# A change to a kernel

A Trainium2 kernel in Tile. Each change is traced through the code before it is run; then its result is given, and at the end why.

## The inputs

From the reference program:

~~~python
D_MODEL = 4096
BATCH = 1
SEQ = 256
DEPTH = 2
N_MEM = 256
REC_WIDTH = 3 * D_MODEL // 4
XA_HEADS = 4
XA_HEAD_DIM = D_MODEL // (4 * XA_HEADS)
XA_WIDTH = XA_HEADS * XA_HEAD_DIM
IN_WIDTH = 2 * REC_WIDTH + 2 * XA_WIDTH
MIX_WIDTH = REC_WIDTH + XA_WIDTH
S5_GROUP = 16
S5_GROUPS = REC_WIDTH // S5_GROUP
S5_STATE = 64
S5_DT_MIN = 1e-3
S5_DT_MAX = 1e-1
LRU_BLOCK = 256
LRU_BLOCKS = REC_WIDTH // LRU_BLOCK
LRU_C = 8.0
CONV_W = 4
N_MIXERS = 2
N_A = (DEPTH + 1) // 2
N_B = DEPTH // 2
EPS = 1e-6
kernel_name = 'hybrid_s5_rglru_memxattn_sandwich'
~~~

The reference program's inputs, by name, type and shape:

~~~text
x: float32 [1, 256, 4096]
mem: float32 [1, 256, 4096]
w_in: float32 [2, 4096, 8192]
w_kv: float32 [2, 4096, 2048]
w_out: float32 [2, 4096, 4096]
pre_norm: float32 [2, 4096]
post_norm: float32 [2, 4096]
mem_norm: float32 [2, 4096]
s5_lam_re: float32 [1, 192, 64]
s5_lam_im: float32 [1, 192, 64]
s5_log_step: float32 [1, 192]
s5_b_re: float32 [1, 192, 64, 16]
s5_b_im: float32 [1, 192, 64, 16]
s5_c_re: float32 [1, 192, 16, 64]
s5_c_im: float32 [1, 192, 16, 64]
s5_d: float32 [1, 3072]
s5_w_glu: float32 [1, 3072, 3072]
s5_b_glu: float32 [1, 3072]
lru_conv_w: float32 [1, 4, 3072]
lru_conv_b: float32 [1, 3072]
lru_w_a: float32 [1, 12, 256, 256]
lru_b_a: float32 [1, 12, 256]
lru_w_x: float32 [1, 12, 256, 256]
lru_b_x: float32 [1, 12, 256]
lru_lam: float32 [1, 3072]
~~~

## The kernel

This version passes the check below. Parts that the changes do not touch are left out, as marked.

~~~python
from collections import deque
from contextlib import ExitStack
import numpy as np
import concourse.bass as bass
import concourse.tile as tile
from concourse import mybir
from concourse._compat import with_exitstack
from concourse.masks import make_identity
F32 = mybir.dt.float32
F32R = mybir.dt.float32r
I32 = mybir.dt.int32
AF = mybir.ActivationFunctionType
ALU = mybir.AluOpType
PSUM = bass.MemoryType.PSUM
DRAM = bass.MemoryType.DRAM
D = 4096
T = 256
E = 3072
XA = 1024
EPS = 1e-6
KD = D // 128
KE = E // 128
KX = XA // 128
NT = 96
BT = 48
TH = T // 2
MAGIC = 12582912.0
SM = {}
# ... lines 29 to 33 left out
SM_W = _o
def size(ap):
    n = 1
    for s in ap.shape[1:]:
        n *= s
    return n
class Trunk:
    def __init__(self, ctx, tc, I, out):
        self.tc, self.nc, self.I, self.out = tc, tc.nc, I, out
# ... lines 43 to 47 left out
        self.step = -6
        self.side = deque()
        self.steps = []
        self.done = set()
        self.fine = False
        self.late = 0
    def _dve(self, c):
        self.dve_t += c
    def tt(self, out, a, b, op):
        self._dve(1.04 * size(out) + 70)
        self.nc.vector.tensor_tensor(out=out, in0=a, in1=b, op=op)
    def add(self, out, a, b):
        self.tt(out, a, b, ALU.add)
    def sub(self, out, a, b):
        self.tt(out, a, b, ALU.subtract)
    def mul(self, out, a, b):
        self.tt(out, a, b, ALU.mult)
    def stt(self, out, a, s, b, op0, op1):
        self._dve(1.04 * size(out) + 130)
        self.nc.vector.scalar_tensor_tensor(out=out, in0=a, scalar=s, in1=b, op0=op0, op1=op1)
    def ts(self, out, a, s1, op0, s2=None, op1=None):
        self._dve(0.55 * size(out) + 70)
        if op1 is None:
            self.nc.vector.tensor_scalar(out=out, in0=a, scalar1=s1, scalar2=None, op0=op0)
        else:
            self.nc.vector.tensor_scalar(out=out, in0=a, scalar1=s1, scalar2=s2, op0=op0, op1=op1)
    def vcopy(self, out, a):
        self._dve(0.7 * size(out) + 70)
        self.nc.vector.tensor_copy(out=out, in_=a)
    def recip(self, out, a):
        self._dve(7 * size(out) + 70)
        self.nc.vector.reciprocal(out=out, in_=a)
    def act(self, out, a, f=AF.Identity, **kw):
        self.act_t += 0.86 * size(out) + 110
        self.nc.scalar.activation(out=out, in_=a, func=f, **kw)
    def acopy(self, out, a):
        self.act_t += 0.86 * size(out) + 110
        self.nc.scalar.copy(out=out, in_=a)
    def mm(self, out, lhsT, rhs, start, stop, cost):
        self.pe_t += cost
        self.nc.tensor.matmul(out, lhsT=lhsT, rhs=rhs, start=start, stop=stop)
    def dma(self, out, in_):
        out, in_ = (a.bitcast(F32) if a.dtype == F32R else a for a in (out, in_))
        self.nc.sync.dma_start(out=out, in_=in_)
    def fill(self):
        if self.pieces:
            self.pieces.popleft()()
    def at(self, k, fn):
        self.due.setdefault(max(k, self.step + self.late), deque()).append(fn)
    def hook(self, i, fn):
        self.hooks.setdefault(i, []).append(fn)
    def setup(self):
        tc, ctx = self.tc, self.ctx
        P = lambda name, bufs, **kw: ctx.enter_context(tc.tile_pool(name=name, bufs=bufs, **kw))
        self.cpool = P("const", 1)
        self.wraw = P("wraw", 3)
# ... lines 104 to 106 left out
        self.ev = P("ev", 3)
        self.stp = P("st", 2)
# ... lines 109 to 111 left out
        self.pm = self.ps_m.tile([128, 2, T], F32, name="pm")
        self.dram = P("dram", 1, space=DRAM)
        dt = lambda n, s, d=F32: self.dram.tile(s, d, name=n, tag=n)
        self.uF = dt("uF", [KE, 128, T])
        self.uHL = dt("uHL", [2, E, T])
        self.gF = dt("gF", [KE, 128, T])
        self.gHL = dt("gHL", [2, KE, 128, T])
        self.sil = dt("sil", [KE, 128, T])
        self.hs = dt("hs", [KE, 128, T])
        self.og = dt("og", [KD, 128, T])
        self.h1 = dt("h1", [KD, 128, T])
        self.qd = [dt(f"qd{i}", [KX, 128, T]) for i in range(2)]
        self.sq = [dt(f"sqd{i}", [KX, 128, T]) for i in range(2)]
        self.kd = [dt(f"kd{i}", [KX, 128, T]) for i in range(2)]
        self.vd = [dt(f"vd{i}", [2, 128, XA]) for i in range(2)]
        c = self.cpool
        self.sm = c.tile([128, SM_W], F32, name="sm")
        self.ones = c.tile([128, 128], F32, name="ones")
        self.ident = c.tile([128, 128], F32, name="ident")
        self.n4sp = c.tile([128, KE], F32, name="n4sp")
        self.acc = c.tile([128, 2, T], F32, name="acc")
        self.rbx = c.tile([128, T], F32, name="rbx")
        self.rbm = c.tile([128, T], F32, name="rbm")
        self.colm = c.tile([128, 2], F32, name="colm")
        self.nc.vector.memset(self.ones, 1.0)
        make_identity(self.nc, self.ident)
    def small(self, name, i, n=1):
        o, w = SM[name]
        return self.sm[:, o + i:o + i + n]
    def acc_square(self, src, first):
        sq = self.stp.tile([128, 2, T], F32, name="sq", tag="sq", bufs=1)
        self.act(sq, src, AF.Square)
        if first:
            self.vcopy(self.acc, sq)
        else:
            self.add(self.acc, self.acc, sq)
    def rstd(self, rb, col, when, then=None):
        nc = self.nc
        st = {}
        def s0():
            ps = self.pm[:, 0, :]
            st["ps"] = ps
            for n in range(2):
                for j in range(2):
                    self.mm(ps[:, n:n + 1], self.acc[:, j, n * 128:n * 128 + 128], self.ones[:, 0:1],
                            j == 0, j == 1, 100)
        def s1():
            v = self.stp.tile([128, 8], F32, name="nv", tag="nv", bufs=2)
            st["v"] = v
            self.ts(v[:, 0:2], st["ps"][:, 0:2], 1.0 / D, ALU.mult, EPS, ALU.add)
            self.act(v[:, 2:4], v[:, 0:2], AF.Sqrt)
            self.act_t += 2700
        def s2():
            v = st["v"]
            self.recip(v[:, 4:6], v[:, 2:4])
            self.mul(v[:, 6:8], v[:, 4:6], v[:, 4:6])
            self.mul(v[:, 6:8], v[:, 6:8], v[:, 0:2])
            self.ts(v[:, 6:8], v[:, 6:8], -0.5, ALU.mult, 1.5, ALU.add)
            self.mul(col, v[:, 4:6], v[:, 6:8])
            dg = self.ev.tile([128, T], F32, name="dg", tag="e1")
            st["dg"] = dg
            for n in range(2):
                self.ts(dg[:, n * 128:n * 128 + 128], self.ident, col[:, n:n + 1], ALU.mult)
        def s3():
            ps = self.pm[:, 0, :]
            st["ps2"] = ps
            for n in range(2):
                self.mm(ps[:, n * 128:n * 128 + 128], self.ones, st["dg"][:, n * 128:n * 128 + 128],
                        True, True, 220)
        def s4():
            self.vcopy(rb, st["ps2"])
            if then is not None:
                then()
        for i, f in zip((1, 2, 3, 5, 6), (s0, s1, s2, s3, s4)):
            self.at(when + i, f)
    def prep(self, src, gain, layer, dst, ks, square=False, last=False, rb=None, col=None):
        st = self.stp.tile([128, 2, T], F32, name="st", tag="st")
        for j, k in enumerate(ks):
            self.dma(st[:, j, :], src[k])
        def go():
            for j, k in enumerate(ks):
                g = self.small(gain, layer * KD + k)
                self.act(dst[:, 0, k, :], st[:, j, :], AF.Identity, scale=g)
                self.stt(dst[:, 1, k, :], st[:, j, :], g, dst[:, 0, k, :].bitcast(F32), ALU.mult, ALU.subtract)
            if square:
                self.acc_square(st, ks[0] == 0)
                if last:
                    self.rstd(rb, col, self.step + 1)
        return go
    def prep_phase(self, start, src, gain, layer, dst, square=False, rb=None, col=None, spacing=1):
        def load(c):
            if c >= KD // 2:
                return
            f = self.prep(src, gain, layer, dst(), (2 * c, 2 * c + 1), square, c == KD // 2 - 1, rb, col)
            def go():
                f()
                load(c + 2)
            self.hook(start + int(c * spacing), go)
        self.hook(start - 3, lambda: load(0))
        self.hook(start - 2, lambda: load(1))
    def add_phase(self, w, nm, ks, operand, evac, mc=4, kc=2, vproj=False, ready=lambda kg: True, m0=0):
        nkg = len(ks) // kc
        for mg in range(nm // mc):
            grp = {}
            for kg in range(nkg):
                self.steps.append(dict(w=w, idx=mg * nkg + kg, mg=mg, kg=kg, nkg=nkg, grp=grp, mc=mc, kc=kc,
                                       ks=ks[kg * kc:kg * kc + kc], operand=operand, evac=evac, v=vproj, m0=m0,
                                       ready=(lambda mg=mg, kg=kg: mg > 0 or ready(kg))))
    def load_w(self, i):
        if not 0 <= i < len(self.steps):
            return
        s = self.steps[i]
        raw = self.wraw.tile([128, 1024], F32, name="raw", tag="raw")
        self.dma(raw, s["w"][s["idx"]])
        s["raw"] = raw
    def split_w(self, i):
        if not 0 <= i < len(self.steps):
            return
        s = self.steps[i]
        raw = s.pop("raw")
        s["hi"], s["lo"] = [], []
        for h in range(2):
            hi = self.whi.tile([128, 512], F32R, name="hi", tag="hi")
            lo = self.wlo.tile([128, 512], F32R, name="lo", tag="lo")
            s["hi"].append(hi)
            s["lo"].append(lo)
            self.acopy(hi, raw[:, h * 512:h * 512 + 512])
            np_ = 2 if self.fine else 1
            for j in range(np_):
                def piece(j=j, h=h, hi=hi, lo=lo, n=512 // np_):
                    c = slice(j * n, j * n + n)
                    r = slice(h * 512 + j * n, h * 512 + j * n + n)
                    self.sub(lo[:, c], raw[:, r], hi[:, c].bitcast(F32))
                self.pieces.append(piece)
    def mm_step(self, i):
        s = self.steps[i]
        if "custom" in s:
            s["custom"](s)
            return
        hi, lo = s["hi"], s["lo"]
        X = s["operand"]()
        grp, mc, kc = s["grp"], s["mc"], s["kc"]
        if s["kg"] == 0:
            if s["v"]:
                grp["acc"] = [self.ps_acc.tile([128, 512], F32, name="acc", tag="acc") for _ in range(2)]
            else:
                grp["acc"] = [self.ps_acc.tile([128, 2, T], F32, name="acc", tag="acc") for _ in range(mc // 2)]
        for kk, k in enumerate(s["ks"]):
            first = s["kg"] == 0 and kk == 0
            last = s["kg"] == s["nkg"] - 1 and kk == kc - 1
            xh, xl = X[:, 0, k, :], X[:, 1, k, :]
            if s["v"]:
                wh, wl = hi[kk], lo[kk]
                for n in range(2):
                    a = grp["acc"][n]
                    r = slice(n * 128, n * 128 + 128)
                    self.mm(a, xh[:, r], wh, first, False, 217)
                    self.mm(a, xl[:, r], wh, False, False, 217)
                    self.mm(a, xh[:, r], wl, False, last, 217)
            else:
                for m in range(mc):
                    a = grp["acc"][m // 2][:, m % 2, :]
                    h, c = (kk * mc + m) // 4, (kk * mc + m) % 4 * 128
                    wh, wl = hi[h][:, c:c + 128], lo[h][:, c:c + 128]
                    self.mm(a, wh, xh, first and m % 2 == 0, False, 109)
                    self.mm(a, wh, xl, False, False, 109)
                    self.mm(a, wl, xh, False, last and m % 2 == 1, 109)
        if s["kg"] == s["nkg"] - 1:
            acc = grp["acc"]
            if s["v"]:
                for n in range(2):
                    self.at(self.step + 1 + (0 if s["m0"] else 2 * n), lambda n=n: s["evac"](s["m0"] + s["mg"], n, acc[n]))
            else:
                for m in range(mc):
                    self.at(self.step + 1 + (max(0, m - 1) if mc != 4 else m), lambda m=m: s["evac"](s["m0"] + s["mg"] * mc + m, acc[m // 2][:, m % 2, :]))
        del s["hi"], s["lo"]
    def run_side(self):
        while self.side and self.dve_t < self.pe_t and self.act_t < self.pe_t:
            self.late = 1
            try:
                if next(self.side[0]) == "wait":
                    return
            except StopIteration:
                self.side.popleft()
            finally:
                self.late = 0
    def run(self):
        n = len(self.steps)
        i = -5
        while i < n or self.due or self.side:
            self.step += 1
            for f in self.hooks.pop(i, ()):
                f()
            q = self.due.pop(self.step, None)
            while q:
                q.popleft()()
                self.fill()
                if not q:
                    q = self.due.pop(self.step, None)
            if not 0 <= i < n or self.steps[i]["ready"]():
                if 0 <= i < n:
                    self.mm_step(i)
                self.split_w(i + 2)
                i += 1
                w = i + 4
            else:
                self.pe_t += 2616
                w = -1
            self.dve_t = max(self.dve_t, self.pe_t - 3000)
            self.act_t = max(self.act_t, self.pe_t - 3000)
            self.run_side()
            while self.pieces:
                self.fill()
            self.load_w(w)
    def e(self, tag, dt=F32):
        return self.ev.tile([128, T], dt, name=tag, tag=tag)
    def ev_u0(self, m, ps):
        u, uh, ul = self.e("e1"), self.e("e2", F32R), self.e("e3", F32R)
        self.mul(u, ps, self.rbx)
        self.acopy(uh, u)
        def b():
            self.sub(ul, u, uh.bitcast(F32))
        def c():
            self.dma(self.uF[m], u)
            self.dma(self.uHL[0, m * 128:m * 128 + 128], uh)
            self.dma(self.uHL[1, m * 128:m * 128 + 128], ul)
            self.done.add(("u", m))
        self.at(self.step + 1, b)
        self.at(self.step + 2, c)
    def ev_silu(self, dst):
        def f(m, ps):
            g, sg, o = self.e("e1"), self.e("e2"), self.e("e3")
            self.mul(g, ps, self.rbx)
            self.act(sg, g, AF.Sigmoid)
            self.at(self.step + 1, lambda: self.mul(o, g, sg))
            self.at(self.step + 2, lambda: self.dma(dst[m], o))
        return f
    def ev_row(self, dst, rb):
        def f(m, ps):
            o = self.e("e1")
            self.mul(o, ps, rb)
            self.at(self.step + 2, lambda: self.dma(dst[m], o))
        return f
    def ev_v(self, dst, tag="sq"):
        def f(half, n, ps):
            o = self.stp.tile([128, 2, T], F32, name=tag, tag=tag, bufs=1 if tag == "sq" else 2).rearrange("p a b -> p (a b)")
            self.act(o, ps, AF.Identity, scale=self.colm[:, n:n + 1])
            self.dma(dst[n, :, half * 512:half * 512 + 512], o)
        return f
    def put_mixed(self, X, k, y):
        self.acopy(X[:, 0, k, :], y)
        self.at(self.step + 1, lambda: self.sub(X[:, 1, k, :], y, X[:, 0, k, :].bitcast(F32)))
    def ev_glu(self, m, ps):
        st = self.stp.tile([128, 2, T], F32, name="st", tag="st")
        self.dma(st[:, 0, :], self.gF[m])
        self.dma(st[:, 1, :], self.sil[m])
        sg, y = self.e("e1"), self.e("e2")
        self.act(sg, ps, AF.Sigmoid, bias=self.small("bglu", m))
        def b():
            self.mul(y, sg, st[:, 0, :])
            self.mul(y, y, st[:, 1, :])
            self.put_mixed(self.B, m, y)
        self.at(self.step + 1, b)
    def ev_out0(self, m, ps):
        o = self.e("e1")
        self.act(o, ps, AF.Identity, scale=self.small("post", m))
        sq = self.e("e2")
        self.act(sq, ps, AF.Square)
        def b():
            if m < 2:
                self.vcopy(self.acc[:, m, :], sq)
            else:
                self.add(self.acc[:, m % 2, :], self.acc[:, m % 2, :], sq)
            if m == KD - 1:
                self.rstd(self.rbx, self.colm2, self.step + 1, then=self.boundary)
                self.boundary_begin()
                self.boundary_load(0)
                self.boundary_load(1)
        self.at(self.step + 1, b)
        self.at(self.step + 2, lambda: self.dma(self.og[m], o))
    def boundary_begin(self):
        self.bdctx = ExitStack()
        self.bd = self.bdctx.enter_context(self.tc.tile_pool(name="bd", bufs=3))
        self.bdl = {}
    def boundary_load(self, c):
        if c >= KD // 2:
            return
        o = self.bd.tile([128, 2, T], F32, name="bo", tag="bo", bufs=2)
        x = self.bd.tile([128, 2, T], F32, name="bx", tag="bx", bufs=2)
        for j in range(2):
            self.dma(o[:, j, :], self.og[2 * c + j])
            self.dma(x[:, j, :], self.I["x"][2 * c + j])
        self.bdl[c] = (o, x)
    def boundary(self):
        self.B = self.big.tile([128, 2, KD, T], F32R, name="Bhn", tag="B")
        rb = self.rbx.unsqueeze(1).to_broadcast([128, 2, T])
        for c in range(KD // 2):
            r = {}
            def f0(c=c, r=r):
                o, x = self.bdl.pop(c)
                h = self.bd.tile([128, 2, T], F32, name="bh", tag="bh", bufs=3)
                r["h"] = h
                self.mul(h, o, rb)
                self.fill()
                self.add(h, h, x)
                self.boundary_load(c + 2)
            def f1(c=c, r=r):
                for j in range(2):
                    k = 2 * c + j
                    self.act(self.B[:, 0, k, :], r["h"][:, j, :], AF.Identity, scale=self.small("pre", KD + k))
                r["sq"] = self.bd.tile([128, 2, T], F32, name="bs", tag="bs", bufs=1)
                self.act(r["sq"], r["h"], AF.Square)
            def f2(c=c, r=r):
                h = r["h"]
                for j in range(2):
                    k = 2 * c + j
                    self.stt(self.B[:, 1, k, :], h[:, j, :], self.small("pre", KD + k),
                             self.B[:, 0, k, :].bitcast(F32), ALU.mult, ALU.subtract)
                if c == 0:
                    self.vcopy(self.acc, r["sq"])
                else:
                    self.add(self.acc, self.acc, r["sq"])
                for j in range(2):
                    self.dma(self.h1[2 * c + j], h[:, j, :])
                if c == KD // 2 - 1:
                    self.rstd(self.rbx2, self.colm2, self.step + 1, then=self.set_rb)
            w = self.step + 1 + 7 * c // 4
            self.at(w, f0)
            self.at(w + 1, f1)
            self.at(w + 2, f2)
    def set_rb(self):
        self.rbx = self.rbx2
        self.bdctx.close()
        self.lru_begin()
    def ev_g1(self, m, ps):
        st = self.stp.tile([128, 2, T], F32, name="st", tag="st")
        self.dma(st[:, 0, :], self.hs[m])
        g, sg = self.e("e1"), self.e("e2")
        self.mul(g, ps, self.rbx)
        self.act(sg, g, AF.Sigmoid)
        def b():
            self.mul(g, g, sg)
            self.mul(g, g, st[:, 0, :])
            self.put_mixed(self.A, m, g)
        self.at(self.step + 1, b)
    def ev_out1(self, m, ps):
        if m == 0:
            self.fin = self.big.tile([128, 2, KD, T], F32, name="Bfin", tag="B")
        o = self.fin[:, 0, m, :]
        self.act(o, ps, AF.Identity, scale=self.small("post", KD + m))
        sq = self.e("e2")
        self.act(sq, ps, AF.Square)
        self.dma(self.fin[:, 1, m, :], self.h1[m])
        def b():
            if m < 2:
                self.vcopy(self.acc[:, m, :], sq)
            else:
                self.add(self.acc[:, m % 2, :], self.acc[:, m % 2, :], sq)
            if m == KD - 1:
                self.rstd(self.rbm, self.colm2, self.step + 1, then=self.final)
        self.at(self.step + 1, b)
    def final(self):
        for c in range(KD // 4):
            k = slice(4 * c, 4 * c + 4)
            rb = self.rbm.unsqueeze(1).to_broadcast([128, 4, T])
            o = self.fin[:, 0, k, :]
            self.mul(o, o, rb)
            self.add(o, o, self.fin[:, 1, k, :])
            self.dma(self.out[k].rearrange("k p t -> p k t"), o)
    def poly(self, p, x, cs):
        self.ts(p, x, cs[0], ALU.mult, cs[1], ALU.add)
        for c in cs[2:]:
            self.mul(p, p, x)
            self.ts(p, p, c, ALU.add)
# ... lines 486 to 560 left out
    def s5(self):
        I, at = self.I, self.at
        es = ExitStack()
        sp = es.enter_context(self.tc.tile_pool(name="s5", bufs=2))
        X0 = self.big.tile([128, 16384], F32, name="Bs5", tag="B")
        XN = BT * 2 * (TH + 1)
        X = X0[:, 0:XN].rearrange("p (n c t) -> p n c t", n=BT, c=2)
        tail = lambda o, n: X0[:, XN + o:XN + o + n]
        cf = sp.tile([128, 7 * NT], F32, name="cf", bufs=1)
        ar, ai, nai, kr, nki, k2r, nk2i = (cf[:, i * NT:(i + 1) * NT] for i in range(7))
        A2 = sp.tile([128, NT, 2, 2], F32, name="A2", bufs=1)
# ... lines 572 to 576 left out
        self.dma(th, I["s5l"][:, 2, :])
        yield "wait"
        yield "wait"
        self.ts(lr, lr, -1e-4, ALU.min)
        yield from self.exp_gen(dt, th, tmp[0:4] + [ki])
# ... lines 582 to 617 left out
        self.mul(t0, ar, ai)
        self.ts(A2[:, :, 0, 1], t0, 2.0, ALU.mult)
        self.ts(A2[:, :, 1, 0], t0, -2.0, ALU.mult)
        self.nc.gpsimd.memset(X[:, :, :, 0:1], 0.0)
        d0s = [sp.tile([128, 128], F32, name=f"d0{i}", tag=f"d0{i}", bufs=1) for i in range(2)]
        for t in d0s:
            self.nc.gpsimd.memset(t, 0.0)
        yield
        st = {}
        def load_h(i):
            if i >= NT // 2 or ("h", i) in st:
                return
            braw = tail(2560 + 512 * (i % 2), 512)
            self.dma(braw, I["s5b"][i])
            stack = sp.tile([128, 2, T], F32R, name="stack", tag="stack")
            src = self.uHL[:, i * 64:i * 64 + 64, :].rearrange("s (j c) t -> s c j t", j=2)
            for s in range(4):
                self.dma(stack[32 * s:32 * s + 32], src[s % 2])
            st["h", i] = [braw, stack, None]
        def split_h(i):
            if i >= NT // 2 or ("h", i) not in st or st["h", i][2] is not None:
                return
            s = st["h", i]
            b = sp.tile([128, 512], F32R, name="bhl", tag="bhl")
            s[2] = b
            self.acopy(b, s[0])
            at(self.step + 1, lambda: self.sub(b[64:128], s[0][64:128], b[64:128].bitcast(F32)))
        def ptmp(n):
            o = 1536 + 512 * (n % 2)
            return (tail(o, 256).rearrange("p (c t) -> p c t", c=2),
                    tail(o + 256, 256).rearrange("p (c t) -> p c t", c=2))
        def x_mm(blk, n):
            i = blk * BT + n
            ps = self.ps_x.tile([128, 2, T], F32, name="psx", tag="x")
            s = st["h", i // 2]
            for c in range(2):
                o = (i % 2) * 256 + c * 128
                self.mm(ps[:, c, :], s[2][:, o:o + 128], s[1][:, i % 2, :], True, True, 109)
            st["x", n] = ps.rearrange("p c (t e) -> p c e t", e=2)
            if i % 2 == 1:
                del st["h", i // 2]
        def x_act(blk, n):
            i = blk * BT + n
            ps = st["x", n]
            p1, p2 = ptmp(n)
            self.act(p1, ps[:, :, 0, :], AF.Identity, scale=ar[:, i:i + 1])
            self.act(p2[:, 0, :], ps[:, 1, 0, :], AF.Identity, scale=nai[:, i:i + 1])
            self.act(p2[:, 1, :], ps[:, 0, 0, :], AF.Identity, scale=ai[:, i:i + 1])
        def x_dve(blk, n):
            ps = st.pop(("x", n))
            p1, p2 = ptmp(n)
            xo = X[:, n, :, 1:]
            self.add(xo, ps[:, :, 1, :], p1)
            self.fill()
            self.add(xo, xo, p2)
        v4 = lambda t: t.rearrange("p (c j m) -> p c j m", c=2, j=4)
        def y_load(ct, part):
            s = st.setdefault(ct, {})
            if part == 0:
                s["craw"] = v4(tail(1536 + 256 * (ct % 2), 256))
                self.dma(s["craw"], I["s5c"][ct])
            elif part == 1:
                s["b2"] = v4(tail(2048 + 256 * (ct % 2), 256))
                self.dma(s["b2"], I["s5b2"][ct])
            else:
                s["u"] = sp.tile([128, T], F32, name="u", tag="u")
                self.dma(s["u"], self.uF[ct])
        def y_coef(ct):
            s = st[ct]
            P = v4(tail(3584, 256))
            Q = v4(sp.tile([128, 256], F32, name="cQ", tag="cQ", bufs=1))
            g = self.nc.gpsimd
            for i, (re, im) in enumerate(((kr, nki), (k2r, nk2i))):
                C = v4(tail(2560 + 512 * (ct % 2) + 256 * i, 256))
# ... lines 692 to 697 left out
        def d0_mm(ct):
            s = st[ct]
            d = self.pm[:, 0, 0:32]
            for k in range(2):
                for j in range(4):
                    self.mm(d[32 * j:32 * j + 32], s["b2"][:, k, j, :], s["C", 0][:, k, j, :], k == 0, k == 1, 66)
        def d0_copy(ct):
            d = d0s[ct % 2]
            for j in range(4):
                r = slice(32 * j, 32 * j + 32)
                self.acopy(d[r, r], self.pm[r, 0, 0:32])
        def y_mm(blk, ct):
            s = st[ct]
            c = ct - blk * (BT // 4)
            ps = self.pm[:, 1, :].rearrange("p (e t) -> p e t", e=2)
            s["y"] = ps
            self.done.add(("ym", ct))
            ue = s["u"].rearrange("p (t e) -> p e t", e=2)[:, 0, :]
            self.mm(ps[:, 0, :], d0s[ct % 2], ue, True, False, 218)
            for e in range(2):
                for k in range(2):
                    for j in range(4):
                        self.mm(ps[32 * j:32 * j + 32, e, :], s["C", 1 - e][:, k, j, :],
                                X[:, c * 4 + j, k, e:e + TH], e == 1 and k == 0, k == 1, 74)
        def y_tasks(blk, ct, S):
            s = st.setdefault(ct, {})
            y = tail(256 * (ct % 4), 256)
            w = tail(1024 + 256 * (ct % 2), 256)
            r = {}
            def f3():
                v = lambda t: t.rearrange("p (t e) -> p e t", e=2)
                self.stt(v(y), v(s["u"]), self.small("d", ct), s["y"], ALU.mult, ALU.add)
            def f4():
                self.act(w, y, AF.Square)
                self.act(w, w, AF.Identity, scale=0.044715, bias=self.ones[:, 0:1])
            def f8():
                r["h"] = sp.tile([128, T], F32R, name="gh", tag="gh", bufs=1)
                self.acopy(r["h"], y)
            def f9():
                gl = sp.tile([128, T], F32R, name="gl", tag="gl", bufs=1)
                self.sub(gl, y, r["h"].bitcast(F32))
                self.dma(self.gF[ct], y)
                self.dma(self.gHL[0, ct], r["h"])
                self.dma(self.gHL[1, ct], gl)
                self.done.add(("g", ct))
                del st[ct]
            at(S - 5, lambda: y_load(ct, 0))
            at(S - 4, lambda: y_load(ct, 1))
            at(S - 2, lambda: y_coef(ct))
            at(S, lambda: y_load(ct, 2))
            at(S, lambda: d0_mm(ct))
            at(S + 1, lambda: d0_copy(ct))
            at(S + 2, lambda: y_mm(blk, ct))
            at(S + 3, f3)
            at(S + 4, f4)
            at(S + 5, lambda: self.mul(w, w, y))
            at(S + 6, lambda: self.act(w, w, AF.Sigmoid, scale=1.5957691216057308))
            at(S + 7, lambda: self.mul(y, y, w))
            at(S + 8, f8)
            at(S + 9, f9)
        for blk in range(NT // BT):
            for n in range(BT + 2):
                i = blk * BT + n
                if n < BT:
                    while ("u", min(blk * (BT // 4) + BT // 4 - 1, (i + 4) // 4)) not in self.done:
                        yield "wait"
                    if ("h", i // 2) not in st:
                        load_h(i // 2)
                        load_h(i // 2 + 1)
                        for _ in range(4):
                            yield "wait"
                    if st["h", i // 2][2] is None:
                        split_h(i // 2)
                        yield "wait"
                        yield "wait"
                if n >= 2:
                    x_dve(blk, n - 2)
                if 1 <= n <= BT:
                    x_act(blk, n - 1)
                if n < BT:
                    x_mm(blk, n)
                    if n % 2 == 1 and n < BT - 4:
                        load_h(i // 2 + 2)
                    if n % 2 == 0 and n < BT - 2:
                        split_h(i // 2 + 1)
                if n % 3 != 2:
                    yield "wait"
                else:
                    yield
            self.done.add(("seq", blk))
            self.fine = True
            c0 = blk * (BT // 4)
            for t in range(1, TH):
                m = sp.tile([128, BT, 2, 2], F32, name="m", tag="m")
                sb = X[:, :, :, t:t + 1].to_broadcast([128, BT, 2, 2])
                self.mul(m, A2[:, blk * BT:blk * BT + BT], sb)
                self.seqfill()
                xt = X[:, :, :, t + 1]
                self.add(xt, xt, m[:, :, 0, :])
                self.seqfill()
                self.add(xt, xt, m[:, :, 1, :])
                self.seqfill()
                yield
            self.fine = False
            self.done.add(("y", blk))
            S = self.step + 6
            for c in range(BT // 4):
                y_tasks(blk, c0 + c, S + 5 * c // 2)
            while ("ym", c0 + BT // 4 - 1) not in self.done:
                yield "wait"
        while ("g", KE - 1) not in self.done:
            yield "wait"
        es.close()
    def seqfill(self):
        if self.pieces:
            self.fill()
        else:
            self._dve(130)
    def attention(self, layer, X):
        es = ExitStack()
        ap = es.enter_context(self.tc.tile_pool(name=f"att{layer}", bufs=2))
        L = {}
        def load(h):
            if h >= 4:
                return
            q = ap.tile([128, 2, T], F32, name="q", tag="q")
            k = ap.tile([128, 2, T], F32, name="k", tag="k")
            v = ap.tile([128, 2, T], F32, name="v", tag="v")
            s = ap.tile([128, 2, T], F32, name="s", tag="s")
            for j in range(2):
                self.dma(q[:, j], self.qd[layer][2 * h + j])
                self.dma(k[:, j], self.kd[layer][2 * h + j])
                self.dma(s[:, j], self.sq[layer][2 * h + j])
                self.dma(v[:, j], self.vd[layer][j, :, h * 256:h * 256 + 256])
            L[h] = (q, k, v, s)
        load(0)
        for _ in range(3):
            yield "wait"
        for h in range(4):
            load(h + 1)
            q, k, v, s = L.pop(h)
            ps = self.ps_x.tile([128, 2, T], F32, name="pss", tag="x")
            for l in range(2):
                for j in range(2):
                    self.mm(ps[:, l, :], q[:, j, l * 128:l * 128 + 128], k[:, j, :], j == 0, j == 1, 432)
            yield "wait"
            p = ap.tile([128, 2, T], F32, name="p", tag="p", bufs=1)
            sc = ap.tile([128, 8], F32, name="sc", tag="sc")
# ... lines 846 to 853 left out
            self.act_t += 2700
            yield "wait"
            self.recip(sc[:, 6:8], sc[:, 4:6])
            for l in range(2):
                self.ts(p[:, l, :], p[:, l, :], sc[:, 6 + l:7 + l], ALU.mult)
            yield "wait"
            yield "wait"
            pT = ap.tile([128, 2, T], F32, name="pT", tag="pT", bufs=1)
            pst = self.ps_x.tile([128, 2, T], F32, name="pst", tag="x")
            for n in range(2):
                for l in range(2):
                    self.pe_t += 214
                    self.nc.tensor.transpose(pst[:, n, l * 128:l * 128 + 128], p[:, l, n * 128:n * 128 + 128],
                                             self.ident)
            yield "wait"
            self.acopy(pT, pst)
            yield "wait"
            yield "wait"
            pso = self.ps_x.tile([128, 2, T], F32, name="pso", tag="x")
            for d in range(2):
                for n in range(2):
                    self.mm(pso[:, d, :], v[:, n, d * 128:d * 128 + 128], pT[:, n, :], n == 0, n == 1, 432)
            yield "wait"
            self.mul(s, s, pso)
            o = X()[:, :, KE + 2 * h:KE + 2 * h + 2, :]
            self.acopy(o[:, 0], s)
            yield "wait"
            self.sub(o[:, 1], s, o[:, 0].bitcast(F32))
            yield
        self.done.add(("att", layer))
        es.close()
    def lru_setup(self):
        lam = self.small("lam", 0, KE)
        lp = self.lp
        s = [lp.tile([128, KE], F32, name=f"ls{i}", tag=f"ls{i}", bufs=1) for i in range(6)]
        ki = lp.tile([128, KE], I32, name="lki", tag="lki", bufs=1)
# ... lines 890 to 907 left out
    def lru_begin(self):
        self.lpctx = ExitStack()
        self.lp = self.lpctx.enter_context(self.tc.tile_pool(name="lru", bufs=2))
        self.side.append(self.lru_setup())
    def lru_block(self, b, G):
        lp, at = self.lp, self.at
        L = self.lru[b] = {}
        cw = lambda t, m: self.small("cw", t * KE + m)
        def load():
            L["u"] = lp.tile([128, 2, T], F32, name="u", tag="u", bufs=1)
            for j in range(2):
                self.dma(L["u"][:, j], self.uF[2 * b + j])
        def c0():
            L["xc"] = lp.tile([128, 2, T], F32, name="xc", tag="xc")
            for j in range(2):
                m = 2 * b + j
                self.act(L["xc"][:, j], L["u"][:, j], AF.Identity, scale=cw(3, m), bias=self.small("cb", m))
        def c1(j):
            xc, u = L["xc"][:, j], L["u"][:, j]
            for s in (1, 2, 3):
                self.stt(xc[:, s:], u[:, :T - s], cw(3 - s, 2 * b + j), xc[:, s:], ALU.mult, ALU.add)
                self.fill()
        def c2():
            L["xhl"] = lp.tile([128, 2, 2, T], F32R, name="xhl", tag="xhl", bufs=1)
            self.acopy(L["xhl"][:, 0], L["xc"])
        def c3():
            self.sub(L["xhl"][:, 1], L["xc"], L["xhl"][:, 0].bitcast(F32))
        def g0(m):
            i = 2 * b + m
            if m == 0:
                L["r"] = lp.tile([128, 2, T], F32, name="r", tag="r", bufs=1)
                L["ig"] = lp.tile([128, 2, T], F32, name="ig", tag="ig", bufs=1)
            r, ig = L["r"][:, m], L["ig"][:, m]
            self.act(r, L["ps"][0][:, m], AF.Sigmoid, bias=self.small("ba", i))
            self.act(ig, L["ps"][1][:, m], AF.Sigmoid, bias=self.small("bx", i))
            self.act(r, r, AF.Tanh, scale=self.n4sp[:, i:i + 1])
        def g1():
            L["q"] = lp.tile([128, 2, T], F32, name="q", tag="q", bufs=1)
            self.ts(L["q"], L["r"], -1.0, ALU.mult, 1.0, ALU.add)
            self.mul(L["xc"], L["ig"], L["xc"])
        def g2():
            self.act(L["ig"], L["r"], AF.Sqrt, scale=-1.0)
            self.act_t += 2700
            self.recip(L["q"][:, 0], L["q"][:, 0])
        def g3():
            self.recip(L["q"][:, 1], L["q"][:, 1])
        def g4():
            L["a"] = lp.tile([128, 2, T], F32, name="a", tag="a", bufs=1)
            self.stt(L["a"], L["r"], 1.0, L["q"], ALU.add, ALU.mult)
            self.fill()
            self.stt(L["ig"], L["q"], 2.0, L["ig"], ALU.mult, ALU.mult)
        def g5():
            self.nc.vector.memset(L["ig"][:, :, 0:1], 1.0)
            self.fill()
            self.mul(L["xc"], L["xc"], L["ig"])
        def g6():
            for m in range(2):
                self._dve(480)
                self.nc.vector.tensor_tensor_scan(out=L["r"][:, m], data0=L["a"][:, m], data1=L["xc"][:, m],
                                                  initial=0.0, op0=ALU.mult, op1=ALU.add)
        def g7():
            for m in range(2):
                self.dma(self.hs[2 * b + m], L["r"][:, m])
            del self.lru[b]
        for k, f in ((-11, load), (-8, c0), (-7, lambda: c1(0)), (-6, lambda: c1(1)), (-5, c2), (-4, c3),
                     ):
            at(G + k, f)
        L["post"] = ((1, lambda: g0(0)), (2, lambda: g0(1)), (3, g1), (4, g2), (5, g3), (6, g4), (7, g5), (8, g6),
                     (9, g7))
    def gate_step(self, s):
        L = self.lru[s["idx"]]
        hi, lo = s["hi"], s["lo"]
        ps = [self.ps_x.tile([128, 2, T], F32, name="psg", tag="x") for _ in range(2)]
# ... lines 981 to 992 left out
        for k, f in L["post"]:
            self.at(self.step + k, f)
    def build(self):
        I, nc = self.I, self.nc
        self.setup()
        c = self.cpool
        self.colm2 = c.tile([128, 2], F32, name="colm2")
        self.rbx2 = c.tile([128, T], F32, name="rbx2")
        self.dma(self.sm, I["small"])
        self.A = self.big.tile([128, 2, KD, T], F32R, name="A", tag="A")
        allk = list(range(KD))
        A, B = (lambda: self.A), (lambda: self.B)
        self.lru = {}
        mark = {}
        self.add_phase(I["w_u0a"], 8, allk, A, self.ev_u0, mc=8, kc=1)
        self.add_phase(I["w_u0b"], 4, allk, A, self.ev_u0, mc=2, kc=4, m0=8)
        self.add_phase(I["w_u0c"], KE - 12, allk, A, self.ev_u0, m0=12)
        self.add_phase(I["w_g0"], KE, allk, A, self.ev_silu(self.sil))
        self.add_phase(I["w_gq0"], KX, allk, A, self.ev_silu(self.sq[0]))
        self.add_phase(I["w_q0"], KX, allk, A, lambda m, ps: self.ev_row(self.qd[0], self.rbx)(m, ps))
        mark["k0"] = len(self.steps)
        self.add_phase(I["w_k0"], KX, allk, A, self.ev_row(self.kd[0], self.rbm))
        self.add_phase(I["w_v0"], KX, allk, A, self.ev_v(self.vd[0]), vproj=True)
        mark["k1"] = len(self.steps)
        self.add_phase(I["w_k1"], KX, allk, A, self.ev_row(self.kd[1], self.rbm))
        self.add_phase(I["w_v1a"], 4, allk, A, self.ev_v(self.vd[1]), vproj=True)
        mark["glu"] = len(self.steps)
        self.add_phase(I["w_glu"], KE, list(range(KE)), A, self.ev_glu,
                       ready=lambda kg: ("gload", 2 * kg + 1) in self.done)
        mark["out0"] = len(self.steps)
        self.add_phase(I["w_out0"], KD, list(range(KE, KD)) + list(range(KE)), B, self.ev_out0,
                       ready=lambda kg: ("att", 0) in self.done)
        mark["v1"] = len(self.steps)
        self.add_phase(I["w_v1b"], 4, allk, A, self.ev_v(self.vd[1], "st"), vproj=True, m0=1)
        mark["u1"] = len(self.steps)
        ev_u1 = lambda m, ps: self.ev_row(self.uF, self.rbx)(m, ps)
        self.add_phase(I["w_u1a"], 8, allk, B, ev_u1, mc=8, kc=1)
        self.add_phase(I["w_u1b"], 4, allk, B, ev_u1, mc=2, kc=4, m0=8)
        self.add_phase(I["w_u1c"], KE - 12, allk, B, ev_u1, m0=12)
        self.add_phase(I["w_gq1"], KX, allk, B, self.ev_silu(self.sq[1]))
        self.add_phase(I["w_q1"], KX, allk, B, lambda m, ps: self.ev_row(self.qd[1], self.rbx)(m, ps))
        mark["gate1"] = len(self.steps)
        self.add_phase(I["w_g1"], KE, allk, B, self.ev_g1)
        gates = [mark["u1"] + 48 + 11 * b for b in range(12)]
        for b in range(12):
            self.steps.insert(gates[b], dict(w=I["w_lru"], idx=b, custom=self.gate_step, ready=lambda: True))
            self.hook(gates[b] - 12, lambda b=b: self.lru_block(b, self.step + 12))
        mark["out1"] = len(self.steps)
        self.add_phase(I["w_out1"], KD, list(range(KE, KD)) + list(range(KE)), A, self.ev_out1,
                       ready=lambda kg: ("att", 1) in self.done)
        self.prep_phase(-2, I["x"], "pre", 0, A, True, self.rbx, self.colm2, spacing=1.5)
        def newA(tag):
            def f():
                self.A_next = self.big.tile([128, 2, KD, T], F32R, name="A" + tag, tag="A")
            return f
        self.prep_phase(mark["k0"] - 14, I["mem"], "memg", 0, A, True, self.rbm, self.colm)
        self.prep_phase(mark["k1"] - 14, I["mem"], "memg", 1, A)
        def load_g(k):
            if ("gload", k) in self.done:
                return
            self.done.add(("gload", k))
            for s in range(2):
                self.dma(self.A[:, s, k, :], self.gHL[s, k])
        def try_g(k):
            if ("gload", k) in self.done:
                return
            if ("g", k) in self.done:
                load_g(k)
            else:
                self.at(self.step + 1, lambda: try_g(k))
        for k in range(KE):
            self.hook(mark["glu"] - 16 + k // 2 + 2, lambda k=k: try_g(k))
        def start_B():
            self.B = self.big.tile([128, 2, KD, T], F32R, name="Bmix", tag="B")
        def att0():
            start_B()
            while ("v", 0) not in self.done:
                yield "wait"
            yield from self.attention(0, B)
        self.side.append(self.s5())
        self.side.append(att0())
        def mem1():
            self.prep_phase(mark["out0"] + 8, I["mem"], "memg", 1, A, spacing=2)
        self.hook(mark["out0"] + 4, mem1)
        self.hook(mark["k1"] + 8, lambda: self.done.add(("v", 0)))
        def att1_begin():
            self.lpctx.close()
            self.side.append(self.attention(1, A))
        self.hook(gates[-1] + 12, att1_begin)
        self.mark = mark
        self.run()
@with_exitstack
def kernel_body(ctx: ExitStack, tc: tile.TileContext, I: dict, out: bass.AP):
    with tc.manual_schedule():
        Trunk(ctx, tc, I, out).build()
def lay(w, mc=4, kc=2):
    K, M = w.shape
    a = w.reshape(K // 128 // kc, kc, 128, M // 128 // mc, mc, 128).transpose(3, 0, 2, 1, 4, 5)
    return np.ascontiguousarray(a).reshape(-1, 128, kc * mc * 128)
def cols(v):
    return np.ascontiguousarray(v.reshape(-1, 128).T)
def layout(i):
    A = {k: np.asarray(v) for k, v in i.items()}
    r = {}
    r["x"] = np.ascontiguousarray(A["x"][0].T).reshape(KD, 128, T)
    r["mem"] = np.ascontiguousarray(A["mem"][0].T).reshape(KD, 128, T)
    for l in range(2):
        w = A["w_in"][l]
        r[f"w_u{l}a"] = lay(w[:, :1024], 8, 1)
        r[f"w_u{l}b"] = lay(w[:, 1024:1536], 2, 4)
        r[f"w_u{l}c"] = lay(w[:, 1536:E])
        r[f"w_g{l}"] = lay(w[:, E:2 * E])
        r[f"w_q{l}"] = lay(w[:, 2 * E:2 * E + XA])
        r[f"w_gq{l}"] = lay(w[:, 2 * E + XA:])
        kv = A["w_kv"][l]
        r[f"w_k{l}"] = lay(kv[:, :XA])
        if l == 0:
            r["w_v0"] = lay(kv[:, XA:])
        else:
            r["w_v1a"] = lay(kv[:, XA:XA + 512])
            r["w_v1b"] = lay(kv[:, XA + 512:])
        o = A["w_out"][l]
        r[f"w_out{l}"] = lay(np.concatenate([o[E:], o[:E]], axis=0))
    r["w_glu"] = lay(A["s5_w_glu"][0])
    ga = np.stack([A["lru_w_a"][0], A["lru_w_x"][0]], axis=1)
    ga = ga.reshape(12, 2, 2, 128, 2, 128).transpose(0, 3, 1, 2, 4, 5)
    r["w_lru"] = np.ascontiguousarray(ga).reshape(12, 128, 1024)
    parts = {"pre": cols(A["pre_norm"]), "post": cols(A["post_norm"]), "memg": cols(A["mem_norm"]),
             "d": cols(A["s5_d"]), "bglu": cols(A["s5_b_glu"]), "cw": cols(A["lru_conv_w"]),
             "cb": cols(A["lru_conv_b"]), "ba": cols(A["lru_b_a"]), "bx": cols(A["lru_b_x"]),
             "lam": cols(A["lru_lam"])}
    r["small"] = np.concatenate([parts[n] for n in SM], axis=1)
    pl = lambda v: v.reshape(NT, 128).T
# ... lines 1126 to 1140 left out
    r["s5c"] = c.reshape(24, 128, 2, 4, 32)
    return r
def build_nc(arrays):
    import concourse.bacc as _bacc
    nc = _bacc.Bacc("TRN2", target_bir_lowering=False, num_devices=1)
    I = {}
    for name, a in arrays.items():
        I[name] = nc.dram_tensor(f"in_{name}", a.shape, mybir.dt.from_np(a.dtype), kind="ExternalInput").ap()
    out = nc.dram_tensor("out_0", (KD, 128, T), F32, kind="ExternalOutput").ap()
    with tile.TileContext(nc) as tc:
        kernel_body(tc, I, out)
    return nc
def kernel(**inputs):
    from concourse.bass_utils import run_bass_kernel_spmd as _run
    arrays = layout(inputs)
    nc = build_nc(arrays)
    r = _run(nc, [{f"in_{k}": v for k, v in arrays.items()}], core_ids=[0])
    o = np.asarray(r.results[0]["out_0"])
    return np.ascontiguousarray(o.reshape(D, T).T).reshape(1, T, D)
~~~

## The check

Each version is built for the chip and then run in the instruction-level simulator with its race detector on. The run must end, and the outputs must be finite and agree with the reference within bounds. A version can fail by a data race, a semaphore race, a deadlock, NaN or inf, wrong values, a read of memory that it has not written, or a refusal by the build. The simulator fills memory that was never written with NaN and refuses most reads of bytes that still belong to an earlier tile. Tile gives a tile its slot at its first write; tiles of one tag take their slots in the order in which the code first writes them, while other ready work may be reordered; a deadlock over slots is found when the kernel is built.

## Change 1, to the kernel above

~~~diff
--- before.py
+++ after.py
@@ -280,7 +280,7 @@
             acc = grp["acc"]
             if s["v"]:
                 for n in range(2):
-                    self.at(self.step + 1 + (0 if s["m0"] else 2 * n), lambda n=n: s["evac"](s["m0"] + s["mg"], n, acc[n]))
+                    self.at(self.step + 1 + 2 * n, lambda n=n: s["evac"](s["m0"] + s["mg"], n, acc[n]))
             else:
                 for m in range(mc):
                     self.at(self.step + 1 + (max(0, m - 1) if mc != 4 else m), lambda m=m: s["evac"](s["m0"] + s["mg"] * mc + m, acc[m // 2][:, m % 2, :]))
@@ -435,7 +435,7 @@
                     self.dma(self.h1[2 * c + j], h[:, j, :])
                 if c == KD // 2 - 1:
                     self.rstd(self.rbx2, self.colm2, self.step + 1, then=self.set_rb)
-            w = self.step + 1 + 7 * c // 4
+            w = self.step + 1 + 2 * c
             self.at(w, f0)
             self.at(w + 1, f1)
             self.at(w + 2, f2)
@@ -627,7 +627,7 @@
         def load_h(i):
             if i >= NT // 2 or ("h", i) in st:
                 return
-            braw = tail(2560 + 512 * (i % 2), 512)
+            braw = self.stp.tile([128, 2, T], F32, name="st", tag="st").rearrange("p a b -> p (a b)")
             self.dma(braw, I["s5b"][i])
             stack = sp.tile([128, 2, T], F32R, name="stack", tag="stack")
             src = self.uHL[:, i * 64:i * 64 + 64, :].rearrange("s (j c) t -> s c j t", j=2)
@@ -643,9 +643,9 @@
             self.acopy(b, s[0])
             at(self.step + 1, lambda: self.sub(b[64:128], s[0][64:128], b[64:128].bitcast(F32)))
         def ptmp(n):
-            o = 1536 + 512 * (n % 2)
-            return (tail(o, 256).rearrange("p (c t) -> p c t", c=2),
-                    tail(o + 256, 256).rearrange("p (c t) -> p c t", c=2))
+            if n == 0:
+                st["pt"] = [self.stp.tile([128, 2, T], F32, name="sq", tag="sq", bufs=1), self.acc]
+            return [st["pt"][n % 2][:, i].rearrange("p (c t) -> p c t", c=2)[:, :, 0:TH] for i in range(2)]
         def x_mm(blk, n):
             i = blk * BT + n
             ps = self.ps_x.tile([128, 2, T], F32, name="psx", tag="x")
@@ -659,13 +659,13 @@
         def x_act(blk, n):
             i = blk * BT + n
             ps = st["x", n]
-            p1, p2 = ptmp(n)
+            p1, p2 = st["p", n] = ptmp(n)
             self.act(p1, ps[:, :, 0, :], AF.Identity, scale=ar[:, i:i + 1])
             self.act(p2[:, 0, :], ps[:, 1, 0, :], AF.Identity, scale=nai[:, i:i + 1])
             self.act(p2[:, 1, :], ps[:, 0, 0, :], AF.Identity, scale=ai[:, i:i + 1])
         def x_dve(blk, n):
             ps = st.pop(("x", n))
-            p1, p2 = ptmp(n)
+            p1, p2 = st.pop(("p", n))
             xo = X[:, n, :, 1:]
             self.add(xo, ps[:, :, 1, :], p1)
             self.fill()
@@ -771,6 +771,8 @@
                         yield "wait"
                         yield "wait"
                 if n >= 2:
+                    while blk > 0 and ("ym", (blk - 1) * (BT // 4) + (n - 2) // 4) not in self.done:
+                        yield "wait"
                     x_dve(blk, n - 2)
                 if 1 <= n <= BT:
                     x_act(blk, n - 1)
@@ -780,7 +782,7 @@
                         load_h(i // 2 + 2)
                     if n % 2 == 0 and n < BT - 2:
                         split_h(i // 2 + 1)
-                if n % 3 != 2:
+                if n % 4 != 3:
                     yield "wait"
                 else:
                     yield
@@ -803,8 +805,6 @@
             S = self.step + 6
             for c in range(BT // 4):
                 y_tasks(blk, c0 + c, S + 5 * c // 2)
-            while ("ym", c0 + BT // 4 - 1) not in self.done:
-                yield "wait"
         while ("g", KE - 1) not in self.done:
             yield "wait"
         es.close()
@@ -1015,7 +1015,6 @@
         self.add_phase(I["w_v0"], KX, allk, A, self.ev_v(self.vd[0]), vproj=True)
         mark["k1"] = len(self.steps)
         self.add_phase(I["w_k1"], KX, allk, A, self.ev_row(self.kd[1], self.rbm))
-        self.add_phase(I["w_v1a"], 4, allk, A, self.ev_v(self.vd[1]), vproj=True)
         mark["glu"] = len(self.steps)
         self.add_phase(I["w_glu"], KE, list(range(KE)), A, self.ev_glu,
                        ready=lambda kg: ("gload", 2 * kg + 1) in self.done)
@@ -1023,12 +1022,15 @@
         self.add_phase(I["w_out0"], KD, list(range(KE, KD)) + list(range(KE)), B, self.ev_out0,
                        ready=lambda kg: ("att", 0) in self.done)
         mark["v1"] = len(self.steps)
-        self.add_phase(I["w_v1b"], 4, allk, A, self.ev_v(self.vd[1], "st"), vproj=True, m0=1)
+        self.add_phase(I["w_v1"], KX, allk, A, self.ev_v(self.vd[1], "st"), vproj=True)
         mark["u1"] = len(self.steps)
-        ev_u1 = lambda m, ps: self.ev_row(self.uF, self.rbx)(m, ps)
-        self.add_phase(I["w_u1a"], 8, allk, B, ev_u1, mc=8, kc=1)
-        self.add_phase(I["w_u1b"], 4, allk, B, ev_u1, mc=2, kc=4, m0=8)
-        self.add_phase(I["w_u1c"], KE - 12, allk, B, ev_u1, m0=12)
+        def ev_u1(m, ps):
+            if self.rbx is self.rbx2 and self.step > mark.get("ev", 0):
+                mark["ev"] = self.step
+                self.ev_row(self.uF, self.rbx)(m, ps)
+            else:
+                self.at(self.step + 1, lambda: ev_u1(m, ps))
+        self.add_phase(I["w_u1"], KE, allk, B, ev_u1)
         self.add_phase(I["w_gq1"], KX, allk, B, self.ev_silu(self.sq[1]))
         self.add_phase(I["w_q1"], KX, allk, B, lambda m, ps: self.ev_row(self.qd[1], self.rbx)(m, ps))
         mark["gate1"] = len(self.steps)
@@ -1098,19 +1100,18 @@
     r["mem"] = np.ascontiguousarray(A["mem"][0].T).reshape(KD, 128, T)
     for l in range(2):
         w = A["w_in"][l]
-        r[f"w_u{l}a"] = lay(w[:, :1024], 8, 1)
-        r[f"w_u{l}b"] = lay(w[:, 1024:1536], 2, 4)
-        r[f"w_u{l}c"] = lay(w[:, 1536:E])
+        if l == 0:
+            r["w_u0a"] = lay(w[:, :1024], 8, 1)
+            r["w_u0b"] = lay(w[:, 1024:1536], 2, 4)
+            r["w_u0c"] = lay(w[:, 1536:E])
+        else:
+            r["w_u1"] = lay(w[:, :E])
         r[f"w_g{l}"] = lay(w[:, E:2 * E])
         r[f"w_q{l}"] = lay(w[:, 2 * E:2 * E + XA])
         r[f"w_gq{l}"] = lay(w[:, 2 * E + XA:])
         kv = A["w_kv"][l]
         r[f"w_k{l}"] = lay(kv[:, :XA])
-        if l == 0:
-            r["w_v0"] = lay(kv[:, XA:])
-        else:
-            r["w_v1a"] = lay(kv[:, XA:XA + 512])
-            r["w_v1b"] = lay(kv[:, XA + 512:])
+        r[f"w_v{l}"] = lay(kv[:, XA:])
         o = A["w_out"][l]
         r[f"w_out{l}"] = lay(np.concatenate([o[E:], o[:E]], axis=0))
     r["w_glu"] = lay(A["s5_w_glu"][0])
~~~

### Trace

**1. Hunks, in order.**
- a. `mm_step`: v-projection evacuations always at `step+1+2*n`.
- b. `boundary`: spacing `2*c` instead of `7*c//4`; pool `bd`.
- c. `load_h`: `braw` moves from the `X0` tail to pool `stp`, tag `st` (2 slots).
- d. `ptmp`: even `n` uses one `sq` tile (1 slot) made at `n == 0`; odd `n` uses `self.acc`.
- e. `x_act` and `x_dve` pass `p1, p2` through `st["p", n]`.
- f. New wait on `("ym", ...)` before `x_dve` in block 1.
- g. Yield pattern `n % 4 != 3`.
- h. The end-of-block `ym` wait is removed.
- i. `w_v1a` is dropped (16 steps); `w_v1` has 32 steps, tag `st`; one `w_u1` phase (mc=4) with a gated `ev_u1`; tag `acc` of `ps_acc`, tags `e1`, `uF`.
- j. `layout` builds `w_u1` and `w_v{l}`.

The size of `ps_acc`, the `s5` coefficient lines and part of `y_coef` are left out; nothing below rests on them.

**2. Shapes (d, e, j).** `[:, i]` is 256 columns, split `c=2` into 128 each; `0:TH` keeps all 128, matching `ps[:, :, 0, :]`. `braw` is 512 wide as before. `w_u1` has 6×16 = 96 blocks; `w_v1` has 2×16 = 32, and `half` = `mg` is 0 or 1. ScalarE writes SBUF from PSUM; each `add` has at most one PSUM input. All legal.

**3. Does block 0 clobber `self.acc` before the x norm reads it?** The last x prep is hooked at `-2 + int(15*1.5)` = 20, `rstd` gets `step+1`, and `s0` reads `acc` two steps later. Block 0 first waits for `("u", 1)`. The first group has 32 steps, so its evacuations start after step index 31. The `acc` read and the 16 `sq` tiles of that prep all precede the x loop, and the order is safe.

**4. Step indices for the memory norm.** u0 takes 32+16+48 = 96 steps, g0 96, gq0 32, q0 32, so `mark["k0"]` = 256. The mem prep with `square=True` runs at indices 242 to 257, accumulating into `self.acc` and making an `sq` tile each time. `s0` reads `acc` near 259. `ev_v(self.vd[0])` makes `sq` tiles near 304, 306, 320 and 322.

**5. When does block 1's x loop run?** `run_side` advances only while `dve_t < pe_t`; a step adds 24×109 = 2616 to `pe_t`.
- Fixed DVE cost per step: two `sub` pieces of 1.04×512+70, about 1205 (1345 with `fine`), plus evacuations, about 2×336×4/16 ≈ 170.
- Block 0's x loop: 50 trips, three in four ending in `"wait"`, about 38 steps. Its DVE need is 48×672 + 24×602 (the `sub` of `split_h`) ≈ 46700 against about 1240 spare per step plus the 48×218 that `x_mm` adds to `pe_t`, so the waits set the pace. It starts near 34+6 = 40. The `u` gate asks for `u` 11 at trip 40; that arrives near 51. The loop ends near 80.
- The scan: per trip `mul` 192 elements (270) and two `add`s of 96 (170 each), 610, plus 130 for each `seqfill` without a piece. Four pieces exist per step. With r trips a step: 610r + 1345 + 170 + 130(3r−4) = 2616 gives r ≈ 1.6, so 127 trips take about 78 steps, ending near 158.
- Block 1 now starts at once. `ym` for column c comes at `S + 5c//2 + 2`, with `S` ≈ 164, so the last at about 193. The loop ends near 200 to 205.

That is about 40 steps before index 242, so the `acc` scratch use and the long-lived `sq` tile end before the mem prep. Had it overlapped, the single `sq` slot would deadlock; the margin closes this. No `ev_v` falls inside either x loop.

**6. Removed wait (h): `X` overwritten early?** `y_mm` for column c reads `X[:, c*4+j]`. `x_dve(1, m)` writes `X[:, m]` only after `("ym", m//4)` is set. That flag is set inside `y_mm`, in the call that traces the matmuls. For m = 0 it needs column 0, for m = 47 column 11. Reads precede writes in the trace, on one tile `X0`, so the dependency is tracked.

**7. Tail overlap after (h).** Block 0's y tasks use tail ranges 0–1536, 1536–2560, 2560–3584 and 3584–3840. The old `ptmp` (1536–2560) and `braw` (2560–3584) collided with those; hunks c and d take both out of the tail, which removes the clash. `("p", n)` is popped at trip n+2, before the same buffer is rewritten: `x_dve(n-2)` is traced before `x_act(n-1)`, and `x_act(n)` comes a trip later.

**8. Tag `st` slots for `braw`.** At block start h0 and h1 take both slots. Trip 0 splits h0 with two waits, so its `sub` is traced, then splits h1. Trip 1 loads h2 into h0's slot. Trip 2 splits h2; trip 3 loads h3 into h1's slot and plainly yields; trip 4 splits h3; trip 5 loads h4, three steps after h2's split, whose `sub` came one step after it. The last load, at n = 43, is h23, split at n = 44. Each reader is traced before the write two allocations later. Other `st` users (preps at ≤20 and ≥239, and later `ev_glu`, `ev_v` of v1 and `ev_g1`) lie outside both loops.

**9. Shorter schedule before GLU.** `mark["glu"]` becomes 352. Block 1's scan ends near 285–295 and its last `g` about 45 steps later. `ready` holds GLU until `gload` is set, and `try_g` retries. The hook for chunk k, `glu-14+k//2`, still follows its last k1 read at `glu-16+k//2`. `mem1` reloads `A` from `out0+8` to `out0+38`, well before v1. `att0` makes `Bmix` after `s5` ends, before the first `ev_glu` 13 steps into GLU, which itself needs all `gload`s.

**10. Boundary against `w_u1`.** Let V be the step of `mark["v1"]`; the last out0 step is V−1.
- m = 31 evacuates at V+3, `b` at V+4, `rstd` from V+5, `boundary` at V+11, making `Bhn`.
- `f0(c)` at V+12+2c, `f2(c)` at V+14+2c; `f2(15)` at V+44.
- u1 starts at V+32; group kg reads chunks 2kg, 2kg+1 at V+32+kg. Written by V+14+2kg: kg = 0 gives 14 ≤ 32, kg = 15 gives 44 ≤ 47. Every chunk is written first.
- `bs` (1 slot): read at w+2, next written at w+3. `bo`, `bx`: loaded after the reads of c.

**11. Gated `ev_u1` and PSUM slots.** `rstd` from V+45 puts `set_rb` at V+51. Group 0's evacuations fall due at V+48 to V+51 and retry, then run one per step until about V+54. Group 1 writes from V+48, so four `acc` tiles are live; the mc=8 phase of u0 already needs four. The v1 tiles were evacuated at V+32 and V+34. Group 2 starts at V+64, after group 0 is free. The `rstd` matmuls use `pm`, independent of these banks, so no cycle forms.

**12. LRU loads.** `lru_block(0)` is hooked at u1+36, after `lru_begin` at u1+19. Block b loads `uF[2b]`, `uF[2b+1]` near u1+37+11b. Group g is stored by about u1+16(g+1)+g+6. b = 0: about 25 ≤ 37. b = 2, group 1: 39 ≤ 59. b = 10, group 5: 107 ≤ 147. Stale layer-0 `uF` is never loaded.

**13. Weighing.** No fault follows from the printed lines. The riskiest new access is `self.acc` and the single `sq` slot as S5 scratch. It is closed by the hook at `mark["k0"] - 14` = 242 against a block 1 loop ending near 205, an estimate from the cost counters. Next is the delayed evacuation against the unprinted `ps_acc` depth. The forecast is a pass.

Verdict before the run: it passes the check (chance of passing: 72 in 100).

### Result

The version passed the check.

## Why change 1 passed

A near version deadlocked:

~~~text
DeadlockException: Deadlock detected!
Tile e1_26146 (needed by I-26147, InstTensorTensor from kernel.py::58) is waiting for a slot of tag 'e1' (without tag= or offset=, a tile's tag is its name) of pool 'ev' (bufs=3); all of that tag's slots are held by e1_26140, e1_26142, e1_26144.
Tile raw_26217 (needed by I-26218, InstDMACopy from kernel.py::91) is waiting for a slot of tag 'raw' (without tag= or offset=, a tile's tag is its name) of pool 'wraw' (bufs=3); all of that tag's slots are held by raw_26063, raw_26097, raw_26133.
If the tiles on a line above must be live at the same time, raise bufs= for their tag or give some of them another tag.
  line 1156, in kernel: nc = build_nc(arrays)
[cut]
~~~

From that version to this one:

~~~diff
--- before.py
+++ after.py
@@ -1026,5 +1026,6 @@
         mark["u1"] = len(self.steps)
         def ev_u1(m, ps):
-            if self.rbx is self.rbx2:
+            if self.rbx is self.rbx2 and self.step > mark.get("ev", 0):
+                mark["ev"] = self.step
                 self.ev_row(self.uF, self.rbx)(m, ps)
             else:
~~~

The place most likely to break is the deferred `ev_u1`. Group 0's four evacuations fall due at V+48 to V+51, V being the step of `mark["v1"]`, and none may run before `set_rb` at V+51. Each `ev_row` writes an `e1` tile and stores it only at `self.step + 2`, and `P("ev", 3)` gives `e1` three slots.

`self.step > mark.get("ev", 0)` with `mark["ev"] = self.step` admits one evacuation per step, V+51 to V+54. A slot's store is then traced before the write that reuses it. In the earlier kernel `ev_row` was protected by the stagger in `mm_step`, which the retry collapses.

Without the gate all four run at V+51. The message shows it: e1_26140, e1_26142 and e1_26144 hold the slots, and the `mul` I-26147 waits to write e1_26146. The likely cycle runs through `raw`. The three stores are traced on `nc.sync` behind `load_w` (I-26218). That load needs a `raw` slot, which is freed by `sub` pieces traced on VectorE behind I-26147.

The deciding rule comes from the code and the message: a fourth tile of a three-slot tag cannot be written until a holder's last access (here its store) has finished, which deadlocks if that access itself waits behind the write. That deadlock was found at build, so no program existed.

On a chip. No chip run of this version is shown, and a pass in the simulator leaves that open.

The trace in hindsight. Step 11 decided the timing: `set_rb` at V+51 and evacuations one per step to V+54 both recount correctly. It tested only PSUM slots before "no cycle forms" and never counted `e1` against its three slots, so the gate's purpose was missed and step 13 ranked other risks first.

Step 8 is false in "three steps after h2's split": trip 3 yields plainly, so trip 5 can come two steps after, still behind the `sub`.

Step 1 is false in "nothing below rests on them": step 11 rested on the left-out `ps_acc` depth and step 7 on the partly left-out `y_coef`; steps 5 and 9 are cost-counter estimates. The result settles, for the build and simulator, that `ps_acc` suffices and that the `acc` and `sq` scratch use does not collide with the memory norm.

To carry over. When a retry defers several staggered evacuations behind one flag, count how many fire in the step the flag flips, and compare that with the `bufs` of each tag they write, given how many steps later each tile's reader is traced.
